# A change to a kernel

A Trainium2 kernel in raw Bass. Each change is traced through the code before it is run; then its result is given, and at the end why.

## The inputs

From the reference program:

~~~python
D_MODEL = 1024
BATCH = 1
SEQ = 1024
DEPTH = 1
DEC_BATCH = 8
DEC_SEQ = 8
PAST_LEN = 8192
PAGE_SIZE = 128
N_MEM = 256
MEM_HEADS = 4
MEM_DH = D_MODEL // MEM_HEADS
RET_HEADS = 4
RET_W = D_MODEL // 2
RET_DV = RET_W // RET_HEADS
RET_DK = RET_DV // 2
RET_QK = RET_HEADS * RET_DK
RET_CHUNK = 128
ROPE_BASE = 10000.0
RWKV_N = 64
RWKV_W = D_MODEL - RET_W
RWKV_HEADS = RWKV_W // RWKV_N
LORA_W = 64
LORA_A = 64
LORA_G = 128
LNX_EPS = 64e-5
N_RET_COLS = 2 * RET_QK + 2 * RET_W
N_RWKV_COLS = 3 * RWKV_W + LORA_W + LORA_A + LORA_G
N_IN_COLS = N_RET_COLS + N_RWKV_COLS
N_GROUPS = 4
EXP_PER_GROUP = 8
N_EXPERTS = N_GROUPS * EXP_PER_GROUP
TOP_K = 2
D_EXPERT = D_MODEL // 2
MOE_BLOCK = 128
EPS = 1e-6
kernel_name = 'hymba_retnet_rwkv7_hmoe_step'
~~~

The reference program's inputs, by name, type and shape:

~~~text
x_prompt: float32 [1, 1024, 1024]
x_sample: float32 [8, 8, 1024]
mem_prompt: float32 [1, 256, 1024]
state_ret: float32 [1, 8, 4, 64, 128]
state_rwkv: float32 [1, 8, 8, 64, 64]
state_shift: float32 [1, 8, 1792]
cache_mem_k: float32 [1, 8, 256, 4, 256]
cache_mem_v: float32 [1, 8, 256, 4, 256]
g_mix: float32 [1, 1024]
w_in: float32 [1, 1024, 3328]
ret_gn: float32 [1, 512]
rwkv_mu: float32 [1, 1792]
rwkv_w0: float32 [1, 512]
rwkv_w2: float32 [1, 64, 512]
rwkv_a0: float32 [1, 512]
rwkv_a2: float32 [1, 64, 512]
rwkv_g2: float32 [1, 128, 512]
rwkv_k_k: float32 [1, 512]
rwkv_k_a: float32 [1, 512]
rwkv_r_k: float32 [1, 8, 64]
rwkv_lnx_w: float32 [1, 512]
rwkv_lnx_b: float32 [1, 512]
w_out: float32 [1, 1024, 1024]
g_mem_q: float32 [1, 1024]
g_mem_kv: float32 [1, 1024]
w_mq: float32 [1, 1024, 1024]
w_mk: float32 [1, 1024, 1024]
w_mv: float32 [1, 1024, 1024]
w_mo: float32 [1, 1024, 1024]
g_ffn: float32 [1, 1024]
w_group_router: float32 [1, 1024, 4]
b_group_router: float32 [1, 4]
w_expert_router: float32 [1, 1024, 32]
b_expert_router: float32 [1, 32]
w_e_gate: float32 [1, 32, 1024, 512]
w_e_up: float32 [1, 32, 1024, 512]
w_e_down: float32 [1, 32, 512, 1024]
g_final: float32 [1024]
~~~

## The kernel

This version passes the check below. Parts that the changes do not touch are left out, as marked.

~~~python
from contextlib import ExitStack
import numpy as np
import concourse.bass as bass
from concourse import mybir
ALU = mybir.AluOpType
ACT = mybir.ActivationFunctionType
AX = mybir.AxisListType
F32 = mybir.dt.float32
I32 = mybir.dt.int32
U32 = mybir.dt.uint32
P = 128
D = 1024
KC = D // P
SEQ = 1024
DB, DS = 8, 8
NS = DB * DS
NT = SEQ // P
TILES = NT + 1
ROWS = TILES * P
PAST = 8192
NMEM, MH, MDH = 256, 4, 256
# ... lines 22 to 29 left out
NG, EPG = 4, 8
NE = NG * EPG
# ... lines 32 to 118 left out
def wide_row(ap, n):
    return ap.rearrange("(a n) -> a n", a=1).broadcast_to([P, n])
# ... lines 121 to 126 left out
        self.ident, self.i64 = sb("ident", [P, P]), sb("i64", [P, WN])
        self.lev = sb("lev", [P, LEVELS + 1, CH])
        self.mset = sb("mset", [P, 2, 4, P])
        self.after = sb("after", [P, P])
# ... lines 131 to 133 left out
        rows = {"rwkv_r_k": d["rwkv_r_k"][0].rearrange("h n -> (h n)")}
# ... lines 135 to 139 left out
def phase_project(core, PS, odd_hi, odd_lo, w, mx):
    nc, d, sem = core.nc, core.dram, core.sem
    S_ = lambda n: sem("pj_" + n)
# ... lines 143 to 146 left out
    W, HALF, BUFS, MB = 512, KC // 2, 5, 3
# ... lines 148 to 161 left out
    with ExitStack() as ctx:
# ... lines 163 to 174 left out
        with nc.Block() as block:
            @block.sync
            def _(sp):
# ... lines 178 to 186 left out
                def load_x(t):
                    if t >= 2:
                        sp.wait_ge(S_("squares"), t - 1)
                    sp.dma_start(x[:, t % 2], d["x"][t * P:(t + 1) * P, :]).then_inc(S_(f"x_loaded{t % 2}"), 16)
# ... lines 191 to 222 left out
                def load_constants():
                    sp.wait_ge(S_("w_split"), KC * NCH)
                    sp.wait_ge(S_("projected"), TILES * (NCH - 1))
                    with nc.allow_non_contiguous_dma(reason="small rows, once"):
                        for dst, src in mx.constants(d):
                            sp.dma_start(dst, src).then_inc(S_("mixer_consts"), 16)
# ... lines 229 to 283 left out
            def _(v):
                lk = Steps(v, S_("dve_own"))
                def w_low(c, k):
                    n = CHUNKS[c][1]
                    v.wait_ge(S_("w_high"), KC * c + k + 1)
                    src = piece(c, k // HALF)[:, k % HALF * n:(k % HALF + 1) * n]
                    v.scalar_tensor_tensor(w_lo[c % 2][:, k, 0:n], src, g[:, k:k + 1], as_f32(w_hi[c % 2][:, k, 0:n]), ALU.mult, ALU.subtract).then_inc(S_("w_split"), 1)
# ... lines 291 to 295 left out
                def shares(c, t, src, cols):
# ... lines 297 to 308 left out
                    v.scalar_tensor_tensor(out[0:r, n % BUFS, 0:width], src, rstd, pm[0:r, b, 0:width], ALU.mult, ALU.subtract).then_inc(S_("dve_evicted"), 1)
                def evict(c, t):
# ... lines 311 to 314 left out
                    src = PS[:, n % 8, 0:width]
# ... lines 316 to 325 left out
                v.wait_ge(S_("g_loaded"), 16)
# ... lines 327 to 356 left out
            def _(po):
                po.memset(expo[:], -0.5).then_inc(S_("expo"), 1)
                po.wait_ge(S_("expo"), 1)
                for t in range(TILES):
                    po.wait_ge(S_("squares"), t + 1)
                    po.tensor_scalar(st[:, t, 1:2], st[:, t, 0:1], 1.0 / D, EPS, ALU.mult, ALU.add).then_inc(S_("ms"), 1)
# ... lines 363 to 374 left out
            def _(act):
                def w_high(c, k):
# ... lines 377 to 380 left out
                    src = piece(c, k // HALF)[:, k % HALF * n:(k % HALF + 1) * n]
                    act.activation(w_hi[c % 2][:, k, 0:n], src, ACT.Copy, scale=g[:, k:k + 1]).then_inc(S_("w_high"), 1)
# ... lines 383 to 399 left out
                act.dma_start(g[:], d["g_mix"]).then_inc(S_("g_loaded"), 16)
                act.dma_start(ss[:], d["state_shift"]).then_inc(S_("mu_loaded"), 16)
                act.dma_start(mus[:], d["mu_rows"]).then_inc(S_("mu_loaded"), 16)
                act.dma_start(mu[:], wide_row(d["rwkv_mu"][0], NRW)).then_inc(S_("mu_loaded"), 16)
                act.wait_ge(S_("g_loaded"), 16)
# ... lines 405 to 456 left out
def phase_mixers(core, PS, mx):
# ... lines 458 to 465 left out
    with ExitStack() as ctx:
        sb = lambda n, s, t=F32: ctx.enter_context(nc.sbuf_tensor("mx_" + n, s, t))
        pin, rope, vec, wa, g2, ident, i64 = mx.pin, mx.rope, mx.vec, mx.wa, mx.g2, mx.ident, mx.i64
        lev, mset, after, chunk, dbias, cdec, seq, kdec = mx.lev, mx.mset, mx.after, mx.chunk, mx.dbias, mx.cdec, mx.seq, mx.kdec
# ... lines 470 to 491 left out
        S, St = sb("S", [P, RP, RDV]), sb("St", [P, RP, RDV])
# ... lines 493 to 502 left out
        rows = [slice(0, CH), slice(CH, P)]
# ... lines 504 to 514 left out
        S_ = lambda n: sem("mx_" + n)
        before = lambda i, l, g: 2 * (LEVELS - 1) * i + 2 * (l - 1) + g
# ... lines 517 to 519 left out
        with nc.Block() as block:
            @block.sync
            def _(sp):
# ... lines 523 to 544 left out
                def store_ret(i):
                    sp.wait_ge(S_("o_r_ready"), i + 1)
                    sp.dma_start(d["mixed"][i * P:(i + 1) * P, 0:RW], o_r[:]).then_inc(S_("o_r_stored"), 16)
                def store_rwkv(i):
                    sp.wait_ge(S_("o_w_ready"), i + 1)
                    sp.dma_start(d["mixed"][i * P:(i + 1) * P, RW:D], o_w[:]).then_inc(S_("o_w_stored"), 16)
# ... lines 551 to 1011 left out
            def _(pe):
# ... lines 1013 to 1078 left out
                def turn(i):
                    pe.wait_ge(S_("operands"), i + 1)
                    if i >= 1:
                        pe.wait_ge(S_("U_ready"), 2 * i)
                    for n, t in enumerate((A_, B_, R_, K_)):
                        if n == 2 and i >= 1:
                            pe.wait_ge(S_("y_copied"), i)
                        for m in range(HP):
                            ins = pe.transpose(PS[:, n, m * P:(m + 1) * P], stage[:, i % 2, t, m * P:(m + 1) * P], ident[:])
                        ins.then_inc(S_("turned"), 1)
# ... lines 1089 to 1098 left out
                def retention_sample_out():
                    r = slice(0, NS)
                    pe.wait_ge(S_("oT_ready"), 1)
                    for m in range(RP):
                        for q in range(PR):
                            h = 2 * m + q
                            mm(PS[r, 5, hv[h]], oT[:, (q * RP + m) * NS:(q * RP + m + 1) * NS], ident[:], stop=False)
# ... lines 1106 to 1234 left out
                def pair(i):
                    j = i + 1
                    turn(i)
# ... lines 1238 to 1273 left out
                for m in range(HP):
                    for b in range(DB):
                        ins = pe.transpose(PS[:, m, b * WN:(b + 1) * WN], Sv[:, b, 2 * m:2 * m + 2, :].rearrange("p h k -> p (h k)"), ident[0:WN, 0:WN])
# ... lines 1277 to 1283 left out
                turn(NT)
# ... lines 1285 to 1298 left out
                for m in range(HP):
                    mm(PS[r, 5, m * P:(m + 1) * P], AU(m, 0), ident[:], start=m == 0, stop=False)
                for m in range(HP):
                    mm(PS[r, 4, m * P:(m + 1) * P], AU(m, 1), ident[:], start=m == 0, stop=False)
# ... lines 1303 to 1337 left out
                for m in range(HP):
                    ins = pe.transpose(PS[0:WN, 4, m * P:(m + 1) * P], U[:, 2 * NT % 3, m, :], ident[:])
                ins.then_inc(S_("U_turns"), 1)
def phase_attention(core, PS, routed, raw, gate_hi, first_rows, ident):
    nc, d, sem = core.nc, core.dram, core.sem
    S_ = lambda n: sem("at_" + n)
    F32R = mybir.dt.float32r
    NR = NG + NE
    SC = MDH ** -0.5
    MT = NMEM // P
    RING, PIECE = 3, 2
    NPC = KC // PIECE
    WK, WV, W_OUT, WQ, WO = range(5)
    NAMES = ("w_mk", "w_mv", "w_out", "w_mq", "w_mo")
    HB, CLEARS = 3, 5
    with ExitStack() as ctx:
        sb = lambda n, s, t=F32: ctx.enter_context(nc.sbuf_tensor("at_" + n, s, t))
        x_hi, x_lo = sb("x_hi", [P, KC, D], F32R), sb("x_lo", [P, KC, D], F32R)
        with ExitStack() as first:
            y_hi, y_lo = [first.enter_context(nc.sbuf_tensor("at_" + n, [P, KC, D], F32R)) for n in ("y_hi", "y_lo")]
        slots = sb("slots", [P, DB, MT, D])
        Vm = sb("v", [P, MT, D])
# ... lines 1360 to 1368 left out
        O, tmp = sb("O", [P, 2, TILES, NG, EPG]), sb("tmp", [P, 2, TILES, NE])
        M, before = sb("M", [P, TILES, NE]), sb("before", [P, TILES + 1, NE])
        s = sb("s", [P, 12, TILES])
        og, tg, sel = sb("og", [P, TILES, NG]), sb("tg", [P, TILES, NG]), sb("sel", [P, TILES, EPG, NG])
        el, te, o1, o2 = [sb(n, [P, TILES, EPG]) for n in ("el", "te", "o1", "o2")]
        fold, gc = sb("fold", [P, NS]), sb("gc", [P, KC])
        sb("rest", [P, 3 * 2 * KC * P - 32 - (NS + KC + 2 * P + NCNT + 2 * TILES + PAIRS * (CAP + NE) + 4 * TILES * NE + (2 * TILES + 1) * NE + 12 * TILES + 2 * TILES * NG
                                         + TILES * EPG * NG + 4 * TILES * EPG)])
        h = sb("h", [P, HB, D])
        sb("ident_home", [P, P])
        rows = sb("rows", [P, D])
        gf, wr = sb("gf", [P, D]), sb("wr", [P, KC, NR])
        br, L, st = sb("br", [P, NR]), sb("L", [P, TILES, NR]), sb("st", [P, 32])
        gkv, g, expo = sb("gkv", [P, KC]), sb("g", [P, KC]), sb("expo", [P, 2])
        with ExitStack() as first:
            ring = first.enter_context(nc.sbuf_tensor("at_ring", [P, RING, PIECE, D], F32))
        qT, p = sb("qT", [P, KC, P]), sb("p", [P, MH, NMEM])
        bT, hn = sb("bT", [P, KC, P]), sb("hn", [P, D])
# ... lines 1387 to 1392 stand in the diff
        two = lambda b: PS[:, b:b + 2, :].rearrange("p a (c t) -> p (a c) t", t=P)
        flat2 = lambda b: PS[:, b:b + 2, :].rearrange("p a n -> p (a n)")
        piece = lambda a, j: NPC * a + j
# ... lines 1396 to 1408 left out
        with nc.Block(no_gpsimd_drain=True) as block:
            @block.sync
            def _(sp):
                def load_piece(a, j):
                    n = piece(a, j)
                    if n >= RING:
                        sp.wait_ge(S_("split"), n - RING + 1)
# ... lines 1416 to 1424 stand in the diff
                    sp.dma_start(h[:, t % HB], d["x"][t * P:(t + 1) * P, :]).then_inc(S_(f"h_loaded{t % HB}"), 16)
                def store_h1(t):
                    sp.wait_ge(S_("h1_ready"), t + 1)
# ... lines 1428 to 1433 left out
                    n = TILES + i
                    sp.wait_ge(S_("h2_ready"), i + 1)
                    sp.dma_start(d["h2"][i * P:(i + 1) * P, :], h[:, n % HB]).then_inc(S_(f"h_stored{n % HB}"), 16)
# ... lines 1437 to 1473 stand in the diff
                    store_h1(t)
                    if t == 0:
                        sp.wait_ge(S_("v_ready"), MT)
                        sp.dma_start(d["out_mv"].rearrange("(p m) n -> p m n", m=MT), Vm[:]).then_inc(S_("mv_stored"), 16)
                    if t + 3 < TILES:
                        load_mixed(t + 3)
                        load_x(t + 3)
                    if 1 <= t <= 3:
# ... lines 1482 to 1487 stand in the diff
                        sp.dma_start(slots[:, b], d["cache_mem_v"][0, b].rearrange("(p m) h n -> p m (h n)", m=MT)).then_inc(S_(f"values{b}"), 16)
                for i in range(NT):
                    if i == NT - 1:
# ... lines 1491 to 1496 left out
                    if i < CLEARS:
                        lo, hi = NE + NOVER * i // CLEARS, NE + NOVER * (i + 1) // CLEARS
                        sp.dma_start(d["blocks"][lo * P:hi * P, :], d["zero_row"][0:1, 0:D].broadcast_to([(hi - lo) * P, D])).then_inc(S_("blocks_cleared"), 16)
                    if i == NT - 2:
# ... lines 1501 to 1503 left out
                        for dst, src in ((strict[:], d["upper"]), (cnt_c[:], d["count"]), (valid[:], d["valid"]), (token[:], d["token"]), (fold[:], d["i64"])):
                            sp.dma_start(dst, src).then_inc(S_("tables"), 16)
                sp.wait_ge(S_("routed"), NT)
                sp.dma_start(wr[:], d["w_router"]).then_inc(S_("router_s"), 16)
# ... lines 1508 to 1519 left out
            def _(po):
# ... lines 1521 to 1527 left out
                def sample_queries():
# ... lines 1529 to 1532 left out
                    for hd in range(MH):
                        dst = qz[:, 2 * hd:2 * hd + 2, :].rearrange("p c (b x) -> p c b x", x=MH * DS)[:, :, :, hd * DS:(hd + 1) * DS]
                        po.tensor_copy(dst, qT[:, 2 * hd:2 * hd + 2, 0:NS].rearrange("p c (b t) -> p c b t", t=DS)).then_inc(S_("qz"), 1)
# ... lines 1536 to 1549 left out
                for b in range(2):
                    po.indirect_dma_start(xg[:, b], None, d["hn"], bass.IndirectOffsetOnAxis(ap=slot_tok[:, b:b + 1], axis=0)).then_inc(landed[b], 16)
            @block.vector
            def _(v):
                lk = Steps(v, S_("dve"))
                def low(a, j):
                    n = piece(a, j)
                    lo, hi = home[a % 2][1], home[a % 2][0]
                    v.wait_ge(S_("high"), n + 1)
                    ks = slice(PIECE * j, PIECE * (j + 1))
                    if a != WQ:
                        v.tensor_tensor(lo[:, ks, :], ring[:, n % RING], as_f32(hi[:, ks, :]), ALU.subtract).then_inc(S_("split"), 1)
                        return
                    for k in range(PIECE):
                        c = PIECE * j + k
                        ins = v.scalar_tensor_tensor(lo[:, c, :], ring[:, n % RING, k], g[:, c:c + 1], as_f32(hi[:, c, :]), ALU.mult, ALU.subtract)
                    ins.then_inc(S_("split"), 1)
                def mean_square(src, scratch, sums, out):
# ... lines 1568 to 1573 stand in the diff
                    v.wait_ge(S_("mem_high"), m + 1)
                    v.tensor_tensor(a_lo[:, m], Vm[:, m].rearrange("p (c t) -> p c t", t=P), as_f32(a_hi[:, m]), ALU.subtract).then_inc(S_("memT"), 1)
                def keys_turned(m):
                    v.wait_ge(S_("k_turned"), m + 1)
# ... lines 1578 to 1593 left out
                def front(i):
# ... lines 1595 to 1598 left out
                    else:
                        v.wait_ge(S_("mix_turned"), TILES)
# ... lines 1601 to 1612 left out
                def maxima(i, n, bank):
# ... lines 1614 to 1617 left out
                    src = PS[:, bank:bank + 2, :].rearrange("p a (b m) -> p (a b) m", m=NMEM)[:, 0:n, :]
                    lk(v.tensor_reduce(st[:, 12:12 + n], src, AX.X, ALU.max))
# ... lines 1620 to 1634 left out
                def logits(i):
                    v.wait_ge(S_("routed"), i + 1)
                    v.tensor_tensor(L[:, i], PS[:, lg_bank(i), 0:NR], br[:], ALU.add).then_inc(S_("lg_ready"), 1)
                def back_sum(i):
# ... lines 1639 to 1644 left out
                    mean_square(h[:, n % HB], hn[:], st[:, 29:30], ms_c(1)).then_inc(S_("back_ms"), 1)
                def sample_sum():
# ... lines 1647 to 1654 left out
                    v.tensor_tensor(rows[:], h[:, SB], gf[:], ALU.mult).then_inc(S_("h2_gained"), 1)
                def sample_logits():
                    v.wait_ge(S_("routed"), TILES)
                    v.wait_ge(S_("back_rstd"), TILES)
                    v.scalar_tensor_tensor(L[0:NS, NT], PS[0:NS, lg_bank(NT), 0:NR], rstd_c(1)[0:NS], br[0:NS], ALU.mult, ALU.add).then_inc(S_("lg_ready"), 1)
                def back_row(i):
# ... lines 1661 to 1663 left out
                    v.scalar_tensor_tensor(hn[:].rearrange("p (c q) -> p q c", c=KC), by_row(h[:, n % HB]), rstd_c(1), by_row(gf[:]),
# ... lines 1665 to 1668 left out
                def pick(dst, src, best, t, n):
                    lk(red(best, src, AX.X, ALU.max))
                    lk(tt(t, src, bc(best.unsqueeze(2), NT, n), ALU.is_equal))
                    lk(tt(t, t, bc(desc[:, 0:n].unsqueeze(1), NT, n), ALU.mult))
                    lk(red(s[:, 11, 0:NT], t, AX.X, ALU.max))
                    lk(tt(dst, t, bc(s[:, 11, 0:NT].unsqueeze(2), NT, n), ALU.is_equal))
                def prompt_choices():
# ... lines 1676 to 1679 left out
                    gl = L[:, pr, 0:NG]
                    pick(og[:, pr], gl, s[:, 0, pr], tg[:, pr], NG)
                    tt(tg[:, pr], gl, bc(s[:, 0, pr].unsqueeze(2), NT, NG), ALU.subtract).then_inc(S_("g_shift"), 1)
                    lk(tt(sel[:, pr], L[:, pr, NG:NR].rearrange("p t (g e) -> p t e g", g=NG), bc(og[:, pr].unsqueeze(2), NT, EPG, NG), ALU.mult))
# ... lines 1684 to 1688 left out
                    for k, o in enumerate((o1, o2)):
                        ins = tt(O[:, k, pr], bc(og[:, pr].unsqueeze(3), NT, NG, EPG), bc(o[:, pr].unsqueeze(2), NT, NG, EPG), ALU.mult)
# ... lines 1691 to 1722 left out
                def pick_one(dst, src, best, t, n, scale=None):
                    top = s[:, 11, NT:TILES]
                    lk(red(best, src, AX.X, ALU.max))
                    lk(v.scalar_tensor_tensor(t, src, best, desc[:, 0:n], ALU.is_equal, ALU.mult))
                    lk(red(top, t, AX.X, ALU.max))
                    if scale is None:
                        return v.tensor_scalar(dst, t, top, None, ALU.is_equal)
                    return v.tensor_scalar(dst, t, top, scale, ALU.is_equal, ALU.mult)
                def sample_places():
                    at = lambda j: s[:, j, NT:TILES]
                    gl = L[:, NT, 0:NG]
                    v.wait_ge(S_("lg_ready"), TILES)
                    lk(pick_one(og[:, NT], gl, at(0), tg[:, NT], NG, valid[:, NT:TILES]))
                    v.tensor_scalar(tg[:, NT], gl, at(0), None, ALU.subtract).then_inc(S_("g_shift"), 1)
                    lk(tt(sel[:, NT], L[:, NT, NG:NR].rearrange("p (g e) -> p e g", g=NG), bc(og[:, NT].unsqueeze(1), EPG, NG), ALU.mult))
# ... lines 1738 to 1741 left out
                    for k, o in enumerate((o1, o2)):
                        ins = tt(O[:, k, NT], bc(og[:, NT].unsqueeze(2), NG, EPG), bc(o[:, NT].unsqueeze(1), NG, EPG), ALU.mult)
# ... lines 1744 to 1758 left out
                    lk(ins)
                    red(expert[:, :, NT:TILES], tmp[:, :, NT:TILES], AX.X, ALU.add)
                    v.wait_ge(S_("table"), 1)
# ... lines 1762 to 1783 stand in the diff
                keys_turned(1)
                low(WQ, 2)
                v.wait_ge(S_("wv_used"), NPC)
                v.wait_ge(S_("mem_rstd"), 1)
                v.tensor_scalar(Vm[:, 0], flat2(0), st[:, 8:9], None, ALU.mult).then_inc(S_("v_ready"), 1)
# ... lines 1789 to 1795 stand in the diff
                        mix_low(t + 2)
                    if t == NT - 1:
                        h_low(0)
                        for j in range(3):
# ... lines 1800 to 1805 stand in the diff
                    maxima(i, MH, 4)
                    if i >= 1:
                        back_row(i - 1)
# ... lines 1809 to 1830 left out
                for gq in range(2):
                    v.wait_ge(S_("os_high"), 4 * gq + 4)
                    for hd in range(MH):
                        dst = slice(gq * NS // 2, (gq + 1) * NS // 2)
                        low = slice(NS + gq * NS // 2, NS + (gq + 1) * NS // 2)
                        v.tensor_tensor(o_hi[:, 2 * hd:2 * hd + 2, low].rearrange("p c (b t) -> p c b t", t=DS), own_head(hd, (6, 2)[gq]),
                                        as_f32(o_hi[:, 2 * hd:2 * hd + 2, dst]).rearrange("p c (b t) -> p c b t", t=DS), ALU.subtract).then_inc(S_("os_low"), 1)
                prompt_places()
                v.wait_ge(S_("router_s"), 16 * 2)
                tt(wr[:], wr[:], bc(gc[:].unsqueeze(2), KC, NR), ALU.mult).then_inc(S_("wr_gained"), 1)
# ... lines 1841 to 1845 left out
            def _(act):
                def high(a, j):
                    n = piece(a, j)
                    hi = home[a % 2][0]
                    act.wait_ge(S_(f"raw{n % RING}"), 16 * (n // RING + 1))
                    if a == WO and j == NPC - 1:
                        act.wait_ge(S_("mix_out"), TILES)
                    elif a >= W_OUT:
                        act.wait_ge(S_(("wk_used", "wv_used", "w_out_used")[a - W_OUT]), j + 1)
                    if a != WQ:
                        act.copy(hi[:, PIECE * j:PIECE * (j + 1), :], ring[:, n % RING]).then_inc(S_("high"), 1)
                        return
                    for k in range(PIECE):
                        c = PIECE * j + k
                        ins = act.activation(hi[:, c, :], ring[:, n % RING, k], ACT.Copy, scale=g[:, c:c + 1])
                    ins.then_inc(S_("high"), 1)
# ... lines 1862 to 1864 left out
                def mix_high(t):
                    act.wait_ge(S_("mix_turned"), t + 1)
                    if t >= 2:
                        act.wait_ge(S_("mix_out"), t - 1)
                    else:
                        act.wait_ge(S_("wv_used"), NPC)
# ... lines 1871 to 1881 left out
                def query_rows(i):
# ... lines 1883 to 1886 left out
                    else:
                        act.wait_ge(S_("mix_turned"), TILES)
# ... lines 1889 to 1893 left out
                def query_turned(i):
# ... lines 1895 to 1897 left out
                    else:
                        act.wait_ge(S_("split"), NPC * 5)
# ... lines 1900 to 1914 left out
                    act.copy(bT[:], two(6)).then_inc(S_("pT"), 1)
                def o_high(i):
                    act.wait_ge(S_("valued"), i + 1)
# ... lines 1918 to 1938 stand in the diff
                act.wait_ge(S_("wv_used"), NPC)
                act.activation(Vm[:, 1], flat2(2), ACT.Copy, scale=st[:, 9:10]).then_inc(S_("v_ready"), 1)
                high(WQ, 3)
# ... lines 1942 to 1944 left out
                for j in range(3):
                    high(WO, j)
                h_high(1)
                high(WO, 3)
# ... lines 1949 to 1959 left out
                for gq in range(2):
# ... lines 1961 to 1966 left out
                    for hd in range(MH):
                        dst = slice(gq * NS // 2, (gq + 1) * NS // 2)
                        act.copy(o_hi[:, 2 * hd:2 * hd + 2, dst].rearrange("p c (b t) -> p c b t", t=DS), own_head(hd, (6, 2)[gq])).then_inc(S_("os_high"), 1)
# ... lines 1970 to 1980 left out
                act.activation(hn[:], h[:, SB], ACT.Square, scale=D ** -0.5, accum_out=st[:, 29:30]).then_inc(S_("s_square"), 1)
# ... lines 1982 to 1986 left out
                act.activation(hn[:].rearrange("p (c q) -> p q c", c=KC), by_row(rows[:]), ACT.Copy, scale=rstd_c(1)).then_inc(S_("hn_ready"), 1)
# ... lines 1988 to 1994 left out
            def turn(pe, src, bank):
                for c in range(KC):
                    ins = pe.transpose(PS[:, bank + c // 4, c % 4 * P:c % 4 * P + P], src[:, c * P:(c + 1) * P], ident[:])
                return ins
# ... lines 1999 to 2008 left out
                return ins
            @block.tensor
            def _(pe):
# ... lines 2012 to 2029 stand in the diff
                        pe.wait_ge(S_("h1_ready"), t - 1)
                    else:
                        pe.wait_ge(S_("v_ready"), MT)
                    for j in range(NPC):
                        if t == 0:
                            pe.wait_ge(S_("split"), piece(W_OUT, j) + 1)
                        ins = project(pe, W_OUT, j, 2 * (t % 2), a_hi[:, t % 2], a_lo[:, t % 2] if t < NT else None)
                        if t == TILES - 1 and j < NPC - 1:
                            ins.then_inc(S_("w_out_used"), 1)
                    return ins
                def turn_h(i):
# ... lines 2041 to 2046 left out
                    turn(pe, h[:, n % HB], h_bank(i)).then_inc(S_("h_turned"), 1)
                def queries(i):
                    par = (TILES + i) % 2
                    pe.wait_ge(S_("hT"), i + 1)
                    if i == 0:
                        pe.wait_ge(S_("h1_ready"), NT)
                        pe.wait_ge(S_("split"), NPC * WO)
                    elif i >= 2:
                        pe.wait_ge(S_("h2_ready"), i - 1)
                    for j in range(NPC):
                        ins = project(pe, WQ, j, 2, a_hi[:, par], a_lo[:, par] if i < NT else None)
                    ins.then_inc(S_("queried"), 1)
                def turn_q(i):
# ... lines 2060 to 2062 left out
                    turn(pe, rows, 4).then_inc(S_("q_turned"), 1)
# ... lines 2064 to 2070 left out
                def turn_p(i):
                    pe.wait_ge(S_("p_ready"), i + 1)
                    turn(pe, p[:].rearrange("p h m -> p (h m)"), 6).then_inc(S_("p_turned"), 1)
                def values(i):
                    pe.wait_ge(S_("pT"), i + 1)
                    for cc in range(KC):
                        for m in range(MT):
                            ins = pe.matmul(PS[:, 6 + cc // 4, cc % 4 * P:cc % 4 * P + P], Vm[:, m, cc * P:(cc + 1) * P], bT[:, cc // 2 * 2 + m, :],
                                            start=m == 0, stop=m == MT - 1)
                    ins.then_inc(S_("valued"), 1)
                def turn_hn(i):
                    pe.wait_ge(S_("hn_ready"), i + 1)
                    turn(pe, hn, hn_bank(i)).then_inc(S_("hn_turned"), 1)
                def router(i):
                    pe.wait_ge(S_("hnT"), i + 1)
                    for k in range(KC):
                        ins = pe.matmul(PS[:, lg_bank(i), 0:NR], hnT(i)[:, k, :], wr[:, k, :], start=k == 0, stop=k == KC - 1)
                    ins.then_inc(S_("routed"), 1)
                def attend(i):
                    if i == 0:
                        pe.wait_ge(S_("split"), NPC * 5)
# ... lines 2092 to 2097 left out
                    for j in range(NPC):
# ... lines 2099 to 2116 left out
                def sample_values(gq, between=None):
# ... lines 2118 to 2124 left out
                    for hf in range(2):
                        if hf and between is not None:
                            between()
                        for m in range(MT):
                            for b in batches:
                                ins = pe.matmul(PS[strip(b), (2, 4)[gq] + hf, :], bT[:, gq * MT + m, strip(b)], slots[:, b, m, hf * 512:hf * 512 + 512],
                                                start=m == 0, stop=m == MT - 1)
                    ins.then_inc(S_("os_done"), 1)
                def turn_outputs(gq):
                    pe.wait_ge(S_("os_rows"), gq + 1)
                    turn(pe, rows, (6, 2)[gq]).then_inc(S_("os_turned"), 1)
                def turn_residual():
                    pe.wait_ge(S_("os_rows"), 2)
                    for c in range(KC):
                        ins = pe.matmul(PS[:, 4, c * NS:(c + 1) * NS], h[0:NS, SB, c * P:(c + 1) * P], ident[0:NS, 0:NS], start=c == 0, stop=False)
# ... lines 2140 to 2146 left out
                def sample_router():
                    pe.wait_ge(S_("wr_gained"), 1)
                    pe.wait_ge(S_("h2T"), 1)
                    for k in range(KC):
                        ins = pe.matmul(PS[0:NS, lg_bank(NT), 0:NR], bT[:, k, 0:NS], wr[:, k, :], start=k == 0, stop=k == KC - 1)
# ... lines 2152 to 2162 left out
                    pe.matmul(counts, ones[:], M[:, NT], start=False, stop=True)
                prompt_pairs = [k * TILES + t for k in range(2) for t in range(NT)]
                sample_pairs = [k * TILES + NT for k in range(2)]
                def table(pairs):
# ... lines 2167 to 2177 stand in the diff
                memory(WV, 1)
                turn_keys(0)
                memory(WV, 2)
# ... lines 2181 to 2184 left out
                for t in range(TILES):
                    output(t).then_inc(S_("mix_out"), 1)
                    if t + 2 < TILES:
                        turn_mixed(t + 2)
                    if t == NT - 1:
# ... lines 2190 to 2196 stand in the diff
                    queries(i + 1)
                    if i >= 1:
                        turn_hn(i - 1)
# ... lines 2200 to 2208 left out
                for gq in range(2):
                    for m in range(MT):
                        ins = pe.transpose(PS[:, 7, (gq * MT + m) * P:(gq * MT + m + 1) * P], p[:, gq, m * P:(m + 1) * P], ident[:])
# ... lines 2212 to 2234 left out
def phase_experts(core, PS, routed, raw, over_raw, over_at, split, first_rows, ident, final):
    nc, d, sem = core.nc, core.dram, core.sem
    S_ = lambda n: sem("ex_" + n)
# ... lines 2238 to 2241 left out
    with ExitStack() as ctx:
# ... lines 2243 to 2248 left out
        sb("xg_home", [P, 2, D])
# ... lines 2250 to 2259 left out
        e32, of, df = sb("e32", [P, 5, NE]), sb("of", [P, NOVER]), sb("df", [P, 2, PAIRS])
# ... lines 2261 to 2264 left out
        rows = [P if t < NT else NS for t in range(TILES)]
# ... lines 2266 to 2274 left out
        e, h, y = sb("e", [P, DE]), sb("h", [P, DE]), sb("y", [P, 2, D])
# ... lines 2276 to 2294 left out
        def turn_rows(pe, bf):
            for c in range(KC):
                ins = pe.transpose(PS[:, c // 4, c % 4 * P:c % 4 * P + P], xg[:, bf, c * P:(c + 1) * P], ident[:])
            return ins
        def turn_h(pe):
            for c in range(HC):
                ins = pe.transpose(PS[:, HT, c * P:(c + 1) * P], h[:, c * P:(c + 1) * P], ident[:])
# ... lines 2302 to 2311 left out
        with nc.Block() as block:
            @block.sync
            def _(sp):
# ... lines 2315 to 2341 left out
                sp.dma_start(g_rows[:], wide_row(d["g_final"], D)).then_inc(S_("h_rows"), 16)
# ... lines 2343 to 2351 left out
                def store(t, src, done, count):
                    sp.wait_ge(S_(done), count)
                    dst = d["y_p"][t * P:(t + 1) * P, :] if t < NT else d["y_s"]
                    sp.dma_start(dst, src[0:rows[t], t]).then_inc(S_("stored"), 16)
# ... lines 2356 to 2362 left out
            def _(po):
                def gather(n, bf):
# ... lines 2365 to 2367 left out
                    po.indirect_dma_start(xg[:, bf], None, d["hn"], bass.IndirectOffsetOnAxis(ap=idx[:, bf:bf + 1], axis=0)).then_inc(S_(f"rows{bf}"), 16)
# ... lines 2369 to 2375 left out
                def over(j):
# ... lines 2377 to 2381 left out
                    po.indirect_dma_start(xg[:, 0], None, d["hn"], bass.IndirectOffsetOnAxis(ap=idx[:, 0:1], axis=0)).then_inc(S_("ov_rows"), 16)
# ... lines 2383 to 2398 left out
            def _(pe):
# ... lines 2400 to 2411 left out
                def down_piece(n, j):
# ... lines 2413 to 2415 left out
                    for k in range(2):
                        c = 2 * (j - 4) + k
                        for hf in range(2):
                            cols = slice(k * D + hf * 512, k * D + hf * 512 + 512)
# ... lines 2420 to 2458 left out
                for c in range(KC):
                    ins = pe.transpose(PS[:, c // 4, c % 4 * P:c % 4 * P + P], xg[:, 0, c * P:(c + 1) * P], ident[:])
# ... lines 2461 to 2471 left out
                def over(j):
# ... lines 2473 to 2490 left out
                    for hf in range(2):
                        for c in range(HC):
                            ins = pe.matmul(PS[:, OUT + hf, :], hT[:, c, :], over_raw[:, 4 + c // 2, c % 2 * D + hf * 512:c % 2 * D + hf * 512 + 512],
# ... lines 2494 to 2509 left out
            def _(v):
                def low(j, count, n=None):
                    v.wait_ge(S_("w_high"), count)
                    w = home(j, n)
                    v.tensor_tensor(w_lo(w), raw[:, j], as_f32(w_hi(w)), ALU.subtract).then_inc(S_("w_split"), 1)
# ... lines 2515 to 2627 left out
                for n, t in enumerate(ON_PE):
                    for k in range(2):
                        v.tensor_scalar(dg[:, n, k, :], ident[:], comb[:, k, t:t + 1], None, ALU.mult).then_inc(S_("dg"), 1)
# ... lines 2631 to 2663 left out
            def _(act):
                def high(j, loads, free=None, n=None):
                    act.wait_ge(S_(f"w{j}"), 16 * loads)
                    if free is not None:
                        act.wait_ge(S_("w_used"), free)
                    act.copy(w_hi(home(j, n)), raw[:, j]).then_inc(S_("w_high"), 1)
# ... lines 2670 to 2739 left out
                def square(t):
# ... lines 2741 to 2744 left out
                    act.activation(y2[0:rows[t], t], sum_of(t), ACT.Square, scale=D ** -0.5, accum_out=st[0:rows[t], t, 0:1]).then_inc(S_("squares"), 1)
# ... lines 2746 to 2761 left out
def build(nc, dram):
    with ExitStack() as ctx:
        core = Core(nc, ctx, dram)
        PS = ctx.enter_context(nc.psum_tensor("banks", [P, 8, 512], F32))
        F32R = mybir.dt.float32r
        with ExitStack() as mixing:
# ... lines 2768 to 2771 left out
            mx = MixerInputs(lambda n, s, t=F32: mixing.enter_context(nc.sbuf_tensor("mx_" + n, s, t)))
# ... lines 2773 to 2779 left out
        with ExitStack() as weights:
            of = lambda n, s, t=F32R: weights.enter_context(nc.sbuf_tensor("ex_" + n, s, t))
# ... lines 2782 to 2786 left out
            ident = of("ident", [P, P], F32)
        first = xg, [nc.alloc_semaphore(name=f"first_rows{b}") for b in range(2)]
        phase_attention(core, PS, routed, raw, split[2], first, ident)
        core.end_phase_but_pool(nc.alloc_semaphore(name="attention_cleared"))
# ... lines 2791 to 2850 left out
~~~

## The check

Each version is built for the chip and then run in the instruction-level simulator with its race detector on. The run must end, and the outputs must be finite and agree with the reference within bounds. A version can fail by a data race, a semaphore race, a deadlock, NaN or inf, wrong values, a read of memory that it has not written, or a refusal by the build. The simulator fills memory that was never written with NaN and refuses most reads of bytes that still belong to an earlier tile.

## Change 1, to the kernel above

~~~diff
--- before.py
+++ after.py
@@ -1387,6 +1387,7 @@
         sb("o_pad", [P, 8])
         o_hi, o_lo = sb("o_hi", [P, KC, P], F32R), sb("o_lo", [P, KC, P], F32R)
         mem = mk = h[:, 0:MT]
+        mixed_in = lambda t: gf if t % 2 else rows
         qz = Vm[:].rearrange("p m (c t) -> p (m c) t", c=MH)
         as_f32 = lambda ap: ap.bitcast(F32)
         home = ((x_hi, x_lo), (y_hi, y_lo))
@@ -1416,9 +1417,9 @@
                     src = d[NAMES[a]][0].rearrange("(c p) n -> p c n", p=P)[:, PIECE * j:PIECE * (j + 1), :]
                     sp.dma_start(ring[:, n % RING], src).then_inc(S_(f"raw{n % RING}"), 16)
                 def load_mixed(t):
-                    if t:
-                        sp.wait_ge(S_("mix_turned"), t)
-                    sp.dma_start(rows[:], d["mixed"][t * P:(t + 1) * P, :]).then_inc(S_("mixed_loaded"), 16)
+                    if t >= 2:
+                        sp.wait_ge(S_("mix_turned"), t - 1)
+                    sp.dma_start(mixed_in(t)[:], d["mixed"][t * P:(t + 1) * P, :]).then_inc(S_(f"mixed_loaded{t % 2}"), 16)
                 def load_x(t):
                     if t >= HB:
                         sp.wait_ge(S_(f"h_stored{t % HB}"), 16 * (t // HB))
@@ -1437,37 +1438,36 @@
                 def store_hn(i):
                     sp.wait_ge(S_("hn_ready"), i + 1)
                     sp.dma_start(d["hn"][i * P:(i + 1) * P, :], hn[:]).then_inc(S_("hn_stored"), 16)
-                sp.dma_start(mem, d["mem_prompt"][0].rearrange("(p m) n -> p m n", m=MT)).then_inc(S_("mem_loaded"), 16)
+                sp.dma_start(ident[:], d["ident"]).then_inc(S_("ident_loaded"), 16)
+                for m in range(MT):
+                    sp.dma_start(mem[:, m], d["mem_prompt"][0].rearrange("(p m) n -> p m n", m=MT)[:, m]).then_inc(S_(f"mem_loaded{m}"), 16)
                 load_piece(WK, 0)
-                sp.dma_start(ident[:], d["ident"]).then_inc(S_("small"), 16)
-                sp.dma_start(gkv[:], d["g_mem_kv"]).then_inc(S_("small"), 16)
-                sp.dma_start(g[:], d["g_mem_q"]).then_inc(S_("small"), 16)
+                sp.dma_start(gkv[:], d["g_mem_kv"]).then_inc(S_("gkv_loaded"), 16)
                 load_piece(WK, 1)
                 load_piece(WK, 2)
+                load_piece(WK, 3)
+                sp.dma_start(g[:], d["g_mem_q"]).then_inc(S_("g_loaded"), 16)
                 load_mixed(0)
+                load_mixed(1)
                 load_x(2)
-                load_piece(WK, 3)
                 for j in range(NPC):
                     load_piece(WV, j)
-                with nc.allow_non_contiguous_dma(reason="small"):
-                    for dst, src in [(wr[:, :, 0:NG], d["w_group_router"][0].rearrange("(p c) n -> p c n", p=P)),
-                                     (wr[:, :, NG:NR], d["w_expert_router"][0].rearrange("(p c) n -> p c n", p=P)),
-                                     (br[:, 0:NG], wide_row(d["b_group_router"][0], NG)), (br[:, NG:NR], wide_row(d["b_expert_router"][0], NE)),
-                                     (gf[:], wide_row(d["g_ffn"][0], D))]:
-                        sp.dma_start(dst, src).then_inc(S_("consts"), 16)
                 for j in range(NPC):
                     load_piece(W_OUT, j)
                 sp.wait_ge(S_("k_ready"), MT)
                 sp.dma_start(d["out_mk"].rearrange("(p m) n -> p m n", m=MT), mk).then_inc(S_("mk_stored"), 16)
-                for j in range(3):
+                for j in range(NPC):
                     load_piece(WQ, j)
                 sp.wait_ge(S_("mk_stored"), 16)
                 sp.wait_ge(S_("k_turned"), MT)
                 load_x(0)
                 load_x(1)
-                load_piece(WQ, 3)
-                load_mixed(1)
                 load_mixed(2)
+                with nc.allow_non_contiguous_dma(reason="small"):
+                    for dst, src in [(wr[:, :, 0:NG], d["w_group_router"][0].rearrange("(p c) n -> p c n", p=P)),
+                                     (wr[:, :, NG:NR], d["w_expert_router"][0].rearrange("(p c) n -> p c n", p=P)),
+                                     (br[:, 0:NG], wide_row(d["b_group_router"][0], NG)), (br[:, NG:NR], wide_row(d["b_expert_router"][0], NE))]:
+                        sp.dma_start(dst, src).then_inc(S_("consts"), 16)
                 for t in range(TILES):
                     if t == TILES - 1:
                         load_piece(WO, 3)
@@ -1482,6 +1482,8 @@
                         load_piece(WO, t - 1)
                     if t + 3 >= TILES:
                         load_h1(t + 3 - TILES)
+                sp.wait_ge(S_("mix_turned"), TILES)
+                sp.dma_start(gf[:], wide_row(d["g_ffn"][0], D)).then_inc(S_("gf_loaded"), 16)
                 def load_values(gq):
                     sp.wait_ge(S_("keys_used"), gq + 1)
                     for b in range(4 * gq, 4 * gq + 4):
@@ -1568,6 +1570,7 @@
                     lk(v.tensor_tensor_reduce(scratch, src, src, 1.0, 0.0, ALU.mult, ALU.add, sums))
                     return v.tensor_scalar(out, sums, 1.0 / D, EPS, ALU.mult, ALU.add)
                 def mem_turned(m):
+                    v.wait_ge(S_("gkv_loaded"), 16)
                     v.wait_ge(S_("mem_turned"), m + 1)
                     v.tensor_tensor(Vm[:, m].rearrange("p (c t) -> p c t", t=P), two(2 * m), gkv[:].unsqueeze(2).to_broadcast([P, KC, P]), ALU.mult).then_inc(S_("mem_gained"), 1)
                 def mem_low(m):
@@ -1762,22 +1765,22 @@
                     v.tensor_copy(slot_tok[:], PS[:, TABLE, 0:NE]).then_inc(S_("slots_known"), 1)
                     v.wait_ge(S_("exps_s"), 1)
                     weights(slice(NT, TILES), tg[:, NT:TILES])
-                v.wait_ge(S_("mem_loaded"), 16)
+                mem_turned(0)
+                mem_turned(1)
+                low(WK, 0)
+                mem_low(0)
+                mem_low(1)
+                low(WK, 1)
                 for m in range(MT):
                     lk(v.tensor_tensor_reduce(kT[:, 4 * m:4 * m + 4].rearrange("p c n -> p (c n)"), mem[:, m], mem[:, m], 1.0, 0.0, ALU.mult, ALU.add, st[:, 10 + m:11 + m]))
                 v.tensor_scalar(st[:, 6:8], st[:, 10:12], 1.0 / D, EPS, ALU.mult, ALU.add).then_inc(S_("mem_ms"), 1)
-                v.wait_ge(S_("small"), 16 * 3)
-                for m in range(MT):
-                    mem_turned(m)
-                low(WK, 0)
-                for m in range(MT):
-                    mem_low(m)
-                for j in range(1, NPC):
+                for j in range(2, NPC):
                     low(WK, j)
                 for j in range(NPC):
                     low(WV, j)
                 for j in range(NPC):
                     low(W_OUT, j)
+                v.wait_ge(S_("g_loaded"), 16)
                 low(WQ, 0)
                 keys_turned(0)
                 low(WQ, 1)
@@ -1789,7 +1792,7 @@
                 mix_low(0)
                 low(WQ, 3)
                 mix_low(1)
-                v.wait_ge(S_("consts"), 16 * 5)
+                v.wait_ge(S_("consts"), 16 * 4)
                 for t in range(TILES):
                     add_mix(t)
                     if t + 2 < TILES:
@@ -1800,6 +1803,7 @@
                             low(WO, j)
                 h_low(1)
                 low(WO, 3)
+                v.wait_ge(S_("gf_loaded"), 16)
                 front(0)
                 front(1)
                 for i in range(NT):
@@ -1918,21 +1922,21 @@
                     if i:
                         act.wait_ge(S_("attended"), i)
                     act.copy(o_hi[:], two(6)).then_inc(S_("o_high"), 1)
-                for j in range(2):
-                    high(WK, j)
-                act.wait_ge(S_("small"), 16 * 3)
+                high(WK, 0)
                 for m in range(MT):
                     mem_high(m)
-                for j in range(2, NPC):
+                for j in range(1, NPC):
                     high(WK, j)
                 for j in range(NPC):
                     high(WV, j)
-                for j in range(NPC):
+                for j in range(NPC - 1):
                     high(W_OUT, j)
                 act.wait_ge(S_("mem_rstd"), 1)
                 for m in range(MT):
                     act.wait_ge(S_("wk_used"), NPC)
                     act.activation(mk[:, m], flat2(4 + 2 * m), ACT.Copy, scale=st[:, 8 + m:9 + m]).then_inc(S_("k_ready"), 1)
+                high(W_OUT, NPC - 1)
+                act.wait_ge(S_("g_loaded"), 16)
                 for j in range(3):
                     high(WQ, j)
                 mix_high(0)
@@ -2012,18 +2016,20 @@
                 def memory(a, j):
                     pe.wait_ge(S_("split"), piece(a, j) + 1)
                     for m in range(MT):
+                        if a == WK and j == 0:
+                            pe.wait_ge(S_("memT"), m + 1)
                         ins = project(pe, a, j, (4 if a == WK else 0) + 2 * m, a_hi[:, m], a_lo[:, m])
                     ins.then_inc(S_("wk_used" if a == WK else "wv_used"), 1)
                 def turn_keys(m):
                     pe.wait_ge(S_("k_ready"), MT)
                     turn(pe, mk[:, m], 4 + 2 * m).then_inc(S_("k_turned"), 1)
                 def turn_mixed(t):
-                    pe.wait_ge(S_("mixed_loaded"), 16 * (t + 1))
+                    pe.wait_ge(S_(f"mixed_loaded{t % 2}"), 16 * (t // 2 + 1))
                     if t < 2:
                         pe.wait_ge(S_("kT"), t + 1)
                     else:
                         pe.wait_ge(S_("mixT"), t - 1)
-                    turn(pe, rows, 4 + 2 * (t % 2)).then_inc(S_("mix_turned"), 1)
+                    turn(pe, mixed_in(t), 4 + 2 * (t % 2)).then_inc(S_("mix_turned"), 1)
                 def output(t):
                     pe.wait_ge(S_("mixT"), t + 1)
                     if t >= 2:
@@ -2167,11 +2173,10 @@
                     for i in pairs:
                         ins = pe.matmul(PS[:, TABLE, 0:NE], at_slot[:, i, :], of_block[:, i, :], start=i == prompt_pairs[0], stop=i == sample_pairs[1])
                     return ins
-                pe.wait_ge(S_("mem_loaded"), 16)
-                pe.wait_ge(S_("small"), 16 * 3)
+                pe.wait_ge(S_("ident_loaded"), 16)
                 for m in range(MT):
+                    pe.wait_ge(S_(f"mem_loaded{m}"), 16)
                     turn(pe, mem[:, m], 2 * m).then_inc(S_("mem_turned"), 1)
-                pe.wait_ge(S_("memT"), MT)
                 for j in range(NPC):
                     memory(WK, j)
                 memory(WV, 0)
@@ -2190,7 +2195,7 @@
                         turn_h(0)
                 turn_h(1)
                 queries(0)
-                pe.wait_ge(S_("consts"), 16 * 5)
+                pe.wait_ge(S_("consts"), 16 * 4)
                 turn_q(0)
                 for i in range(NT):
                     scores(i)
~~~

### Trace

1. Hunks in order.
 - `mixed_in`: odd mixed tiles go to `gf`, even ones to `rows`; both are [P, D] F32.
 - `load_mixed`: waits `mix_turned` ≥ t-1 from t = 2; semaphores `mixed_loaded0/1`.
 - SP prologue: `ident` first, `mem` as two DMAs on `mem_loaded0/1`, `gkv` and `g` on their own semaphores, WK 3 and `load_mixed(1)` earlier, all WQ pieces before `mk_stored`, and four `consts` after `load_mixed(2)`.
 - SP tail: `gf` from `g_ffn` after `mix_turned` ≥ TILES, on `gf_loaded`.
 - DVE: `gkv_loaded` in `mem_turned`; reductions into `kT` moved after `low(WK, 1)`; `g_loaded`, `consts` 64 and `gf_loaded` waits.
 - ACT: `mem_high` after one WK piece; `high(W_OUT, 3)` after the `mk` copies; `g_loaded`.
 - PE: `memT` wait per m inside `memory(WK, 0)`; parity waits in `turn_mixed`; `ident_loaded` and `mem_loaded{m}`; `consts` 64.

2. Shapes. `mem[:, m]` is `h[:, m]`, [P, D]. The source `rearrange("(p m) n -> p m n", m=MT)[:, m]` is also [128, 1024], with a contiguous last dimension. Dimension 0 steps partitions, as the Trainium skill's SBUF page demands. `turn(pe, mixed_in(t), ...)` slices `src[:, c*P:(c+1)*P]`, valid on either tensor. No SBUF tensor is added; five more semaphore names are used net (eight new, three gone). The printed lines do not show the total.

3. Memory start-up. PE waits `ident_loaded` 16, then `mem_loaded0` 16, and turns into banks 0-1; then `mem_loaded1` 16 and banks 2-3. DVE waits `gkv_loaded` 16 and `mem_turned` 1, then reads banks 0-1 while PE may be writing banks 2-3. The banks differ, so there is no collision. Each semaphore takes one DMA and is awaited at the full 16, which the DMA page says means all bytes landed.

4. Does DVE read `mem` without a load wait? Its `mem_loaded` wait is gone. The reductions follow `mem_turned(1)`, hence `v.wait_ge(S_("mem_turned"), 2)`, raised by PE transposes that came after both loads. Ordered.

5. Could ACT overwrite `mem` before the late reductions finish? ACT writes `mk[:, m]` (the same bytes) after `mem_rstd` 1. The statistics chain is `mem_ms` from `st[:, 6:8]`, computed after both reductions through `lk`; the unprinted producer of `mem_rstd` is presumably on GpSimd and is unaltered. PE's reads are covered by `wk_used` 4, since projections need the turned `mem`. Closed.

6. Is the `kT` scratch free at its later time? `kT`'s declaration is left out. `keys_turned(0)` writes final keys there while W_OUT is in `x`, WQ is entering `y`, and the ring and `a_hi`/`a_lo` are in use. Keys must survive until `scores`, when `Vm` and `rows` are occupied too. The reductions occur while these same buffers are live and before `keys_turned`, on the same engine and through `lk`. Nothing printed conflicts.

7. First pieces, for a cycle. ACT: `high(WK, 0)` needs `raw0` 16, then `mem_high(0)`, `mem_high(1)`. DVE: both `mem_turned`, `low(WK, 0)` at `high` 1, `mem_low(0)`, `mem_low(1)`, `low(WK, 1)` at `high` 2. ACT reaches `high(WK, 1)` right after `mem_high(1)`. No item waits on a later one.
 SP: `load_piece(WK, 3)` has n = 3 and waits `split` 1, from `low(WK, 0)`. This needs `mem`, `gkv`, `ident` and raw 0, all issued before. `g` comes after this stall, but the first use of `g` is WQ.

8. PE `memory(WK, 0)`: `split` 1, then `memT` 1 before m = 0 (banks 4-5), `memT` 2 before m = 1 (banks 6-7). `mem_low(m)` waits `mem_high` m+1, so `a_hi[:, m]` is ready as well. Later j follow in program order on PE, so they need no further `memT` wait. WV then writes banks 0-3, whose DVE reads precede `memT`.

9. Middle of the weight stream. SP: W_OUT j = 3 is n = 11, waiting `split` 9, from `low(W_OUT, 0)`. That needs `high` 9, whose wait is `wk_used` 1. SP then waits `k_ready` 2. ACT reaches the `mk` copies after `high(W_OUT, 2)`, n = 10, loaded after `split` 8; `wk_used` 4 and `mem_rstd` follow without SP. Then `high(W_OUT, 3)` uses raw n = 11, issued before SP's wait. The `high` count stays in piece order.

10. WQ 3 now precedes `mk_stored`. Is that a deadlock? n = 15 waits `split` 13, from `low(WQ, 0)`. `high(WQ, 0)` needs raw 12, `wv_used` 1 and `g_loaded`; `memory(WV, 0)` precedes `turn_keys(0)` on PE. DVE runs `low(WQ, 0)` before `keys_turned(0)`. So `split` 13 needs no later SP item. SP then waits `k_turned` 2, produced by PE after `k_ready`, before it loads `h[0]`, `h[1]`. The same DMA of `mk` is awaited at 16. Closed. ACT and DVE both wait `g_loaded` before reading `g`.

11. Mixed ping-pong. t = 0 → `rows`, `mixed_loaded0` 16; t = 1 → `gf`, `mixed_loaded1` 16. t = 2 waits `mix_turned` 1, so tile 0 was read; `mixed_loaded0` reaches 32 and PE asks 16*(1+1) = 32. t = 3 waits `mix_turned` 2, reuses `gf`, and PE asks 32 on semaphore 1. t = 8 waits `mix_turned` 7, the turn of tile 6 that read `rows`; PE asks 16*5 = 80, the fifth even load. Each semaphore has one DMA in flight, because the previous one was awaited by PE before the turn that SP waits for. The DMA page's shared-semaphore hazard does not arise.
 At loop trip t = 5, SP needs `mix_turned` 7, from `turn_mixed(6)` issued after `output(4)`; `h1_ready` 6 already lies beyond it. No cycle.

12. `consts` come after `load_mixed(2)`, which needs `mix_turned` 1. That turn needs `mixed_loaded0` 16 and `kT` 1, neither depending on `consts`. DVE waits 64 only after `mix_low(1)`; PE waits 64 before `turn_q(0)`. Four DMAs give 64 exactly. `br` and `wr` are read later.

13. `gf` final contents. SP's reload waits `mix_turned` 9, after all odd turns. Before it, SP waits `h1_ready` 9, from `add_mix(8)`, which DVE runs before its new `gf_loaded` wait. WO 3, n = 19, waits `split` 17, from `low(WO, 0)` at t = 7; also earlier. The printed readers of `gf`, `back_row` and `sample_sum`, are on DVE and belong after `front(0)`. `front` does not feed SP up to that point, so no cycle. `rows` is rewritten by `query_rows`, whose neighbouring wait is `mix_turned` TILES.

14. Weighing: the riskiest new access is mixed data in `gf`, then its reload by `g_ffn`. It is closed by `sp.wait_ge(S_("mix_turned"), TILES)` and `v.wait_ge(S_("gf_loaded"), 16)`. The remaining doubts are unprinted: the home of `kT` and the number of semaphores. No fault follows from the traced lines, so the forecast is that the version passes.

Verdict before the run: it passes the check (chance of passing: 88 in 100).

### Result

The version passed the check. It also gave the right result on a Trainium2 chip.

## Why change 1 passed

A near version failed with a data race:

~~~text
RaceCondition: Single-core race (core 0)
WRITE(at_hn) without proper synchronization with prior op READ(at_ring) which is DVE instruction #705, but this WRITE is only synchronized with DVE instructions through #702. The current op is SDMA packets on HWDGE queue of SP (qSPDynamicHW) engines 0,1,2,3,4,5,6,7,8,9,10,11,12,13,14,15 (#287 on engine 0).
Prior Instruction I-10182 : DVE TensorTensor wait:S[at_high]>=2 out=[dt.float32r@at_x_lo_set+2048:[[8192, 128], [1, 2048]]] in=[dt.float32@at_ring_set+2048:[[6144, 128], [1, 2048]], dt.float32@at_x_hi_set+2048:[[8192, 128], [1, 2048]]] op=AluOpType.subtract  update:S[at_split]++1
[cut]
~~~

From that version to this one:

~~~diff
--- before.py
+++ after.py
@@ -1388,5 +1388,5 @@
         o_hi, o_lo = sb("o_hi", [P, KC, P], F32R), sb("o_lo", [P, KC, P], F32R)
         mem = mk = h[:, 0:MT]
-        mixed_in = lambda t: hn if t % 2 else rows
+        mixed_in = lambda t: gf if t % 2 else rows
         qz = Vm[:].rearrange("p m (c t) -> p (m c) t", c=MH)
         as_f32 = lambda ap: ap.bitcast(F32)
@@ -1467,6 +1467,5 @@
                     for dst, src in [(wr[:, :, 0:NG], d["w_group_router"][0].rearrange("(p c) n -> p c n", p=P)),
                                      (wr[:, :, NG:NR], d["w_expert_router"][0].rearrange("(p c) n -> p c n", p=P)),
-                                     (br[:, 0:NG], wide_row(d["b_group_router"][0], NG)), (br[:, NG:NR], wide_row(d["b_expert_router"][0], NE)),
-                                     (gf[:], wide_row(d["g_ffn"][0], D))]:
+                                     (br[:, 0:NG], wide_row(d["b_group_router"][0], NG)), (br[:, NG:NR], wide_row(d["b_expert_router"][0], NE))]:
                         sp.dma_start(dst, src).then_inc(S_("consts"), 16)
                 for t in range(TILES):
@@ -1484,4 +1483,6 @@
                     if t + 3 >= TILES:
                         load_h1(t + 3 - TILES)
+                sp.wait_ge(S_("mix_turned"), TILES)
+                sp.dma_start(gf[:], wide_row(d["g_ffn"][0], D)).then_inc(S_("gf_loaded"), 16)
                 def load_values(gq):
                     sp.wait_ge(S_("keys_used"), gq + 1)
@@ -1792,5 +1793,5 @@
                 low(WQ, 3)
                 mix_low(1)
-                v.wait_ge(S_("consts"), 16 * 5)
+                v.wait_ge(S_("consts"), 16 * 4)
                 for t in range(TILES):
                     add_mix(t)
@@ -1803,4 +1804,5 @@
                 h_low(1)
                 low(WO, 3)
+                v.wait_ge(S_("gf_loaded"), 16)
                 front(0)
                 front(1)
@@ -2194,5 +2196,5 @@
                 turn_h(1)
                 queries(0)
-                pe.wait_ge(S_("consts"), 16 * 5)
+                pe.wait_ge(S_("consts"), 16 * 4)
                 turn_q(0)
                 for i in range(NT):
~~~

The weakest place was where odd `mixed` tiles land. `load_mixed(1)` is issued before the WV pieces, so the staging buffer must not share bytes with the live `ring`. The code gives the rule: `ring` is entered in `with ExitStack() as first:`, and that block closes before `qT`, `p`, `bT` and `hn` are allocated. The message confirms that `hn` overlaps `ring`. `gf` is allocated before `ring`, outside that block.

In the near version `mixed_in` named `hn`. The prior read matches `low(WK, 1)`: it waits `at_high` 2 and reads `ring` at element 2048, slot 1. With `qT`, `p` and `bT` taking 1024 elements each, `hn` would cover 3072 to 4095, inside that slot if the space is reused from its start. The write is likely `load_mixed(1)`: SP's latest wait on DVE's reads of `ring` was `split` 1, from `low(WK, 0)`. The line `mixed_in = lambda t: gf if t % 2 else rows` removes that overlap.

Borrowing `gf` requires its gains to come later. `mix_turned` ≥ TILES protects the last odd turn from the reload, and `gf_loaded` makes DVE wait for it. `load_mixed` reuses a buffer only after `mix_turned` t - 1.

The trace in hindsight. Steps 11 and 13 decided it: buffer reuse, then the `gf` reload, are correctly traced. The gap is step 2, which checked only shape and added space, and never asked whether `gf` shares bytes with the live `ring`. That was the near version's fault with `hn`. Step 5 guessed at the producer of `mem_rstd`; step 6 rested on the left-out `kT` declaration; step 13 used partly left-out bodies of `front` and `query_rows`, and passed over the left-out `load_h1`, which SP runs before the reload. The pass settles these doubts, and the semaphore total, for the checked run. The chip result is separate evidence.

To carry over. When a change stages early data in an existing SBUF buffer, check which scoped allocation held those bytes and whether it is still live, then check that the buffer's usual contents are reloaded after the last staged read and before their first use.
